# A change to a kernel

A Trainium2 kernel in raw Bass. Each change is traced through the code before it is run; then its result is given, and at the end why.

## The inputs

From the reference program:

~~~python
D_MODEL = 1024
BATCH = 1
SEQ = 512
DEPTH = 2
N_MEM = 256
HEAD_DIM = 64
ROPE_DIM = HEAD_DIM // 4
ROPE_THETA = 500000.0
RMS_EPS = 1e-6
N_TOK_HEADS = 12
N_MEM_HEADS = 4
MIX_WIDTH = (N_TOK_HEADS + N_MEM_HEADS) * HEAD_DIM
MEM_Q = N_MEM_HEADS * HEAD_DIM
D_FF = ((8 * D_MODEL // 3 + 255) // 256) * 256
Q_BLOCK = 128
DSA_KV_RANK = 128
DSA_NOPE = HEAD_DIM - ROPE_DIM
IDX_HEADS = 8
IDX_DIM = 64
DSA_TOPK_MAX = 256
DSA_COLS = [N_TOK_HEADS * HEAD_DIM, DSA_KV_RANK, ROPE_DIM,
            IDX_HEADS * IDX_DIM, IDX_DIM, IDX_HEADS, MEM_Q]
NSA_GROUPS = 2
NSA_HPG = N_TOK_HEADS // NSA_GROUPS
CMP_LEN = 32
CMP_STRIDE = 16
CMP_HIDDEN = 128
SLC_LEN = 64
SLC_TOP_MAX = 16
WIN = 512
NSA_Q_BLOCK = 64
FORCE_SCORE = 1e9
NSA_KV = NSA_GROUPS * HEAD_DIM
NSA_COLS = [N_TOK_HEADS * HEAD_DIM, NSA_KV, NSA_KV, NSA_KV, NSA_KV, NSA_KV, NSA_KV,
            N_TOK_HEADS * 3, MEM_Q]
N_A = (DEPTH + 1) // 2
N_B = DEPTH // 2
N_MIXERS = 2
N_GLA_LAYERS = (DEPTH + 1) // 2
def setup_inputs(seed=0):
    out = dict(first_inputs(seed))
    for name, value in second_inputs(seed + 1).items():
        if name != "x":
            out[name + "_2"] = value
    return out
def setup_inputs(seed=0):
    import zlib
    import numpy as np
    out = dict(_drawn_inputs(seed))
    spreads = {}
    factors = {'mem_norm': 8.0,
     'dsa_ckv_norm': 4.453,
     'nsa_cmp_pos_k': 64.0,
     'gla_b_gate_up_2': 8.0,
     'swa_sinks_2': 8.0,
     'ffn_norm': 3.913,
     'nsa_cmp_pos_v': 5.606,
     'nsa_cmp_k_w1': 4.038,
     'nsa_cmp_k_w2': 3.84}
    for name, (base, spread) in spreads.items():
        noise = np.random.default_rng([zlib.crc32(name.encode()), seed]).standard_normal(out[name].shape)
        drawn = base * np.exp(spread * noise) if base else spread * noise
        out[name] = __import__('jax').numpy.asarray(drawn.astype(out[name].dtype))
    for name, factor in factors.items():
        out[name] = (out[name] * factor).astype(out[name].dtype)
    return out
~~~

## The kernel

This version passes the check below. Parts that the changes do not touch are left out, as marked.

~~~python
from contextlib import ExitStack
import numpy as np
import concourse.bass as bass
from concourse import mybir
F32 = mybir.dt.float32
F32R = mybir.dt.float32r
BF16 = mybir.dt.bfloat16
I32 = mybir.dt.int32
ALU = mybir.AluOpType
ACT = mybir.ActivationFunctionType
AX = mybir.AxisListType
P = 128
SEQ, D, N_MEM, DEPTH = 512, 1024, 256, 2
KT = D // P
TT = SEQ // P
HD, ROPE = 64, 16
# ... lines 17 to 113 left out
PER_PAIR = {n: 18 if n.startswith("nsa") else 8 for n, _ in UNITS}
# ... lines 115 to 117 left out
def attention_unit(kind, u):
    if kind.startswith("nsa"):
# ... lines 120 to 122 left out
def compressed(kind, u):
    return kind.startswith("nsa") and u % 9 == 0
def slot_of(kind, u):
    return u % (9 if kind.startswith("nsa") else 8)
def moved_by_vector(kind, u):
    return not kind.startswith(("nsa", "swa")) and u % 4 == 1
def bank_of(kind, u):
    return u % (3 if kind.startswith("nsa") else 4)
def attention_stream(eng, passes, begin, pair_of_heads):
    for n, (kind, pairs, pair) in enumerate(passes):
        per = PER_PAIR[kind]
# ... lines 134 to 139 left out
        def at(u):
            if u < per:
                return kind, pair, u, pairs - 1
            return (follow[0], follow[2], u - per, 0) if follow else None
        pair_of_heads(per, at)
def heads_before(kind, u):
    return 8 * int(kind[3]) + u // TT
def key_tiles(kind, qt, branch):
    if kind.startswith("mem"):
        return list(range(N_MEM // P))
    if kind.startswith("swa"):
        return [qt - 1, qt] if qt else [0]
    return list(range(qt + 1))
def program(nc, A):
    with ExitStack() as ctx:
# ... lines 155 to 187 left out
        rinv = sb("rinv", [P, 9])
# ... lines 189 to 192 left out
        root, inv_root = rinv[:, 0:TT], oscale[:, 0:TT]
# ... lines 194 to 196 left out
        prob, probT = tmp, sq
# ... lines 198 to 248 left out
            o_tok1 = sb("o_tok1", [P, TT, D], where=s)
            with ExitStack() as s2:
                cmp_w1 = [sb(f"cmp_w1{c}", [P, CMP_PAIRS, P], where=s2) for c in "kv"]
                cmp_x = [sb(f"cmp_x{c}", [P, CMP_PAIRS, 2, N_CMP], where=s2) for c in "kv"]
            q_nsa = sb("q_nsa", [P, TOK_HEADS, SEQ], F32R, s)
        with ExitStack() as s:
            gq = sb("gq", [P, 4, SEQ], where=s)
            gk = sb("gk", [P, 4, SEQ], where=s)
            gv = sb("gv", [P, TT, D], where=s)
            gsilu = sb("gsilu", [P, KT, SEQ], where=s)
            gla_mask = sb("gla_mask", [P, P], I32, s)
            k_inv = sb("k_inv", [P, 4, SEQ], where=s)
            decay = sb("decay", [P, 4, N_CHUNK], where=s)
            with ExitStack() as s2:
                glr = sb("glr", [P, SEQ], where=s2)
                w_gate = sb("w_gate", [16, 4 * P], where=s2)
                g_ab = sb("g_ab", [P, SEQ], where=s2)
                g_la = sb("g_la", [P, SEQ], where=s2)
                g_cum = sb("g_cum", [P, SEQ], where=s2)
                g_exp = sb("g_exp", [P, SEQ], where=s2)
                g_inv = sb("g_inv", [P, SEQ], where=s2)
                g_end = sb("g_end", [P, SEQ], where=s2)
                g_reset = sb("g_reset", [P, SEQ], where=s2)
            k_endT = sb("k_endT", [P, 2, TT, P], where=s)
            state = sb("state", [P, 2, N_CHUNK, 2 * P], where=s)
            attT = sb("attT", [P, 2, TT, P], where=s)
            g_o = [gk, k_inv]
        with ExitStack() as s:
            sq_q = sb("sq_q", [P, KT, SEQ], where=s)
            sk = sb("sk", [P, 2, SEQ], where=s)
            sv = sb("sv", [P, TT, P], where=s)
            k_swa = [sb(f"k_swa_{part}", [P, 2, SEQ], F32R, s) for part in ("hi", "lo")]
            q_swa = sb("q_swa", [P, 2 * SWA_PAIRS, SEQ], F32R, s)
            q_stage2 = sb("q_stage2", [P, 2, SEQ], F32R, s)
            rawmax = sb("rawmax", [P, 9], where=s)
            sinkexp = sb("sinkexp", [P, 9], where=s)
            sink_shift = sb("sink_shift", [P, 9], where=s)
            o_tok2 = sb("o_tok2", [P, TT, D], where=s)
        with ExitStack() as s:
            m = sb("m", [P, KT, SEQ], where=s)
            with ExitStack() as s2:
                gained = sb("gained", [P, KT // 2, SEQ], where=s2)
            mact_hi = sb("mact_hi", [P, HALF_FT, SEQ], F32R, s)
# ... lines 292 to 297 stand in the diff
        def state_bank(n):
            return bank[2 + n % 6][:, 0:2 * P]
        consts_in, mem_in, x_in = sem("consts_in"), sem("mem_in"), [sem("x_in0"), sem("x_in1")]
        cmp_in, gla_in = sem("cmp_in"), sem("gla_in")
        raw_loaded = [sem(f"raw_loaded{b}") for b in range(RAW)]
        hi_ready, lo_ready = sem("hi_ready"), sem("lo_ready")
        chunks_used = sem("chunks_used")
        small_done = sem("small_done")
        evacuated = [sem(f"evacuated{b}") for b in range(2)]
        consts_made = sem("consts_made")
        sq_done, sq_added = sem("sq_done"), sem("sq_added")
        h_made, h_rounded = sem("h_made"), sem("h_rounded")
        h_ready = [sem("h_ready_even"), sem("h_ready_odd")]
        diag_ready, root_ready = sem("diag_ready"), sem("root_ready")
        late_sum, late_inverse, swa_biased = sem("late_sum"), sem("late_inverse"), sem("swa_biased")
        act_made, act_rounded, act_ready = sem("act_made"), sem("act_rounded"), sem("act_ready")
        gain_made = sem("gain_made")
        gain_rounded, gain_split = sem("gain_rounded"), [sem("gain_split_even"), sem("gain_split_odd")]
        gained_sq_done, gained_sq_added = sem("gained_sq_done"), sem("gained_sq_added")
        x_normed, m_scaled = sem("x_normed"), sem("m_scaled")
        x_added = [sem("x_added_even"), sem("x_added_odd")]
        ckv_normed, roped = sem("ckv_normed"), sem("roped")
        idx_ready, idx_relu, idx_weighed = sem("idx_ready"), sem("idx_relu"), sem("idx_weighed")
        idx_added, idx_chain = sem("idx_added"), sem("idx_chain")
        dsa_masked = sem("dsa_masked")
        q_staged, pos0_staged = sem("q_staged"), sem("pos0_staged")
        q_rounded, q_split, k_rounded, k_split = sem("q_rounded"), sem("q_split"), sem("k_rounded"), sem("k_split")
        scores_ready, max_ready, probs_ready = sem("scores_ready"), sem("max_ready"), sem("probs_ready")
        transposed, pv_done, o_done = sem("transposed"), sem("pv_done"), sem("o_done")
        probT_ready = [sem("probT_ready0"), sem("probT_ready1")]
        rawmax_ready, sum_ready, rinv_ready = sem("rawmax_ready"), sem("sum_ready"), sem("rinv_ready")
        sink_shifted, sink_ready = sem("sink_shifted"), sem("sink_ready")
        oscale_ready = sem("oscale_ready")
        cat_rounded = sem("cat_rounded")
        cmp_built, gelu_done = sem("cmp_built"), sem("gelu_done")
        g_absed, g_logged, g_cummed, g_exped, g_ended, g_gated = (sem("g_absed"), sem("g_logged"), sem("g_cummed"),
                                                                  sem("g_exped"), sem("g_ended"), sem("g_gated"))
        g_diffed, gds_ready, state_made = sem("g_diffed"), sem("gds_ready"), sem("state_made")
        go_made, go_rounded, go_split = sem("go_made"), sem("go_rounded"), sem("go_split")
        std_ready = sem("std_ready")
        dve_step, act_step = sem("dve_step"), sem("act_step")
        relu_done, stored = sem("relu_done"), sem("stored")
        def col(name, k=0):
# ... lines 341 to 376 left out
        def both_heads(kind, j, tile):
            q = split_queries(kind)[0]
            for hh in range(2):
                rows, others = slice(HD * hh, HD * hh + HD), slice(HD - HD * hh, P - HD * hh)
# ... lines 381 to 404 left out
        def _(pool):
# ... lines 406 to 420 left out
            def stage(hh, kind, pair, u, i):
                rows = slice(HD * hh, HD * hh + HD)
# ... lines 423 to 430 left out
                if kind.startswith("nsa"):
# ... lines 432 to 434 left out
                q, head, _ = split_queries(kind)
                src = q[:, bass.ds(head + hh + 2 * i, 1), :].rearrange("p a n -> p (a n)")
# ... lines 437 to 440 left out
            def add_sink(kind, pair, u, i):
                head, four = heads_before(kind, u), slice(slot_of(kind, u), slot_of(kind, u) + TT)
                pool.wait_ge(sink_ready, head + 1 + 2 * i)
                nc.gpsimd.tensor_tensor(oscale[:, four], psum_p[:, four], sinkexp[:, four], ALU.add).then_inc(sum_ready, 1)
            def pair_of_heads(per, at):
                for hh in range(2):
                    half = range(hh * per // 2, (hh + 1) * per // 2)
                    if at(0)[0].startswith("swa"):
# ... lines 449 to 453 left out
            def add_normed(name):
# ... lines 455 to 458 left out
                for k in range(1, KT, 2):
                    pool.wait_ge(m_scaled, KT * b + k + 1)
                    nc.gpsimd.tensor_tensor(x[:, k, :], x[:, k, :], tmp[:, k % 2, :], ALU.add).then_inc(x_added[1], 1)
# ... lines 462 to 483 left out
            def index_scores(qt):
# ... lines 485 to 491 left out
                for h in range(IDX_HEADS):
# ... lines 493 to 496 left out
                    nc.gpsimd.tensor_tensor(tile, tile, weighed[c % 2][:, 0:n], ALU.add).then_inc(idx_added, 1)
# ... lines 498 to 524 left out
        def _(pe):
# ... lines 526 to 530 left out
            def three(out, w, xs, first, last, swap=False):
                (wh, wl), (xh, xl) = w, xs
                for n, (a, b) in enumerate(((wh, xh), (wh, xl), (wl, xh))):
                    if swap:
                        a, b = b, a
                    r = nc.tensor.matmul(out, a, b, start=first and n == 0, stop=last and n == 2)
# ... lines 537 to 549 left out
            def column_tile(name, hs=(h_hi, h_lo), n=SEQ, last=True, norm=None, cat=None):
# ... lines 551 to 553 left out
                for k in range(0 if norm else KT):
                    if cat == "gla":
                        pe.wait_ge(go_split, k + 1)
                    elif cat:
# ... lines 558 to 635 left out
            def scores(kind, pair, u, i):
                hh, qt, br = attention_unit(kind, u)
                per, o, l = PER_PAIR[kind], HD * hh, int(kind[3]) if kind[3:] else 0
                g = UNIT0[kind] + pair * per + u
                out = score_bank[bank_of(kind, u)]
                if u % (per // 2) == 0:
                    pe.wait_ge(q_staged, STAGED[kind] + 2 * pair + hh + 1 + 2 * i)
                pe.wait_ge(probs_ready, g - kind.startswith("swa") + per * i)
                if compressed(kind, u):
                    nc.tensor.matmul(out[:, 0:P], ident_b[:, :], masks_b[:, 2 * P:3 * P], start=True, stop=False)
                    for a in range(TT):
                        r = nc.tensor.matmul(out[:, 32 * a:32 * a + N_CMP], q_pos0[o:o + HD, a * P:(a + 1) * P],
                                             k_cmp[o:o + HD, l * N_CMP:(l + 1) * N_CMP], start=False, stop=a == TT - 1)
                    r.then_inc(scores_ready, 1)
                    return
                kts = key_tiles(kind, qt, br)
                n = len(kts) * P
                if kind.startswith("mem"):
                    nc.tensor.matmul(out[:, 0:n], q_plain[o:o + HD, qt * P:(qt + 1) * P], k_mem[o:o + HD, l, pair, :],
                                     start=True, stop=True).then_inc(scores_ready, 1)
                    return
                q = staged(kind)[:, hh, qt * P:(qt + 1) * P]
                if kind == "dsa":
                    ks, mask = [k[:, 0:n] for k in k_dsa], dsa_mask[:, qt, 0:n]
                elif kind.startswith("swa"):
                    ks, mask = [k[:, l, kts[0] * P:(qt + 1) * P] for k in k_swa], masks_b[:, 2 * P - n:2 * P]
                else:
                    ks, mask = [k[:, 2 * (br - 1) + l, 0:n] for k in k_nsa], masks_b[:, P:2 * P]
                for part, k in enumerate(ks):
                    nc.tensor.matmul(out[:, 0:n], q, k, start=part == 0, stop=False)
                m0 = n - P if kind.startswith("nsa") else 0
                nc.tensor.matmul(out[:, m0:n], ident_b[:, :], mask, start=False, stop=True).then_inc(scores_ready, 1)
            def transposes(kind, pair, u, i):
                _, qt, br = attention_unit(kind, u)
                per = PER_PAIR[kind]
                g = UNIT0[kind] + pair * per + u
                pe.wait_ge(probs_ready, g + 3 + per * i)
                pe.wait_ge(probT_ready[g % 2], g // 2 + 1 + per // 2 * i)
                for n in range(1 if compressed(kind, u) else len(key_tiles(kind, qt, br))):
                    r = nc.tensor.transpose(probT_bank[g % 2][:, n * P:(n + 1) * P], prob[:, g % 2, n * P:(n + 1) * P], ident[:, :])
                r.then_inc(transposed, 1)
            def values(kind, pair, u, i):
                hh, qt, br = attention_unit(kind, u)
# ... lines 679 to 685 stand in the diff
                    return
                kts = key_tiles(kind, qt, br)
                for n, kt in enumerate(kts):
                    if kind == "dsa":
                        v = dsa_v[:, kt, :]
                    elif kind.startswith("mem"):
                        v = v_mem[:, l, kt, (2 * pair + hh) * HD:(2 * pair + hh + 1) * HD]
                    elif kind.startswith("swa"):
# ... lines 694 to 700 stand in the diff
                    scores(*at(u))
                for u in range(2):
                    transposes(*at(u))
            def pair_of_heads(per, at):
                for u in range(per):
                    if at(u + 4):
                        scores(*at(u + 4))
                    if at(u + 2):
                        transposes(*at(u + 2))
                    values(*at(u))
            def concat(prefix, kind, units):
                o_tok = output_of(kind)
                pe.wait_ge(o_done, 2 + units)
                for j in range(KT):
                    name = f"{prefix}.{j}"
                    bank_free(JOB[name])
                    for a in range(TT):
                        r = nc.tensor.transpose(of(name)[:, a * P:(a + 1) * P], o_tok[:, a, j * P:(j + 1) * P], ident[:, :])
                    r.then_inc(small_done, 1)
            def up(prefix, tiles, norm):
                n0, t0 = JOB[f"{prefix}.0"], CHUNK[f"{prefix}.0"]
                with pe.Fori(0, tiles // 4) as i:
                    for u in range(4):
                        bank_free(n0 + u, 4, i)
                        chunk_ready(t0 + u, 4, i)
                        out = bank[(n0 + u) % 2][:, :]
                        if u == 0:
                            r = after_norm(out, t0 + u, (h_hi, h_lo), norm)
                        else:
                            for k in range(KT):
                                r = three(out, slot(t0 + u, k), (h_hi[:, k, :], h_lo[:, k, :]), k == 0, k == KT - 1)
                        r.then_inc(chunks_used, 1)
            def down(prefix, hi, lo, tiles, per_tile, step, before):
                n0, t0 = JOB[f"{prefix}.0"], CHUNK[f"{prefix}.0"]
                with pe.Fori(0, KT // step) as i:
                    for j in range(step):
                        bank_free(n0 + j, step, i)
                        for c in range(per_tile):
                            t = t0 + j * per_tile + c
                            chunk_ready(t, step * per_tile, i)
                            ks_ = min(KT, tiles - c * KT)
                            for k in range(ks_):
# ... lines 743 to 748 left out
            pe.sem_inc(pv_done, 2)
# ... lines 750 to 912 left out
            for stage, h in GLA_STAGES:
                if stage == "gate":
                    column_tile(f"gg{h}")
                elif stage == "scores":
                    pe.wait_ge(g_gated, 12)
                    gla_scores(h)
                elif stage == "outputs":
                    gla_outputs(h)
                elif stage == "sum":
                    gla_sum(h)
                elif stage == "norm":
# ... lines 924 to 955 left out
        def _(act):
# ... lines 957 to 979 left out
            def deviation(job, n=SEQ, scale=1.0):
                if job == "sum.final":
                    wait_evacuated(act, job)
                    nc.scalar.activation(rinv[:, 0:2 * TT], oscale[:, 0:2 * TT], ACT.Sqrt, bias=eps[:, 0:1]).then_inc(root_ready, 1)
# ... lines 984 to 1021 left out
            def exponentials(kind, pair, u, i):
                _, qt, br = attention_unit(kind, u)
                per = PER_PAIR[kind]
                g, s4 = UNIT0[kind] + pair * per + u, slot_of(kind, u)
                act.wait_ge(max_ready, g + 1 + per * i)
                act.wait_ge(transposed, g + 1 + per * i)
                if compressed(kind, u):
                    nc.scalar.activation(prob[:, g % 2, 0:P], c_shift[:, :, :].rearrange("p a c -> p (a c)"), ACT.Exp).then_inc(probs_ready, 1)
                    return
                n = P * len(key_tiles(kind, qt, br))
                nc.scalar.activation(prob[:, g % 2, 0:n], score_bank[bank_of(kind, u)][:, 0:n], ACT.Exp, bias=nmax[:, s4:s4 + 1],
                                     accum_out=psum_p[:, s4:s4 + 1]).then_inc(probs_ready, 1)
                if kind.startswith("swa") and u % TT == TT - 1:
                    four = slice(s4 - TT + 1, s4 + 1)
                    act.wait_ge(sink_shifted, heads_before(kind, u) + 1 + 2 * i)
                    nc.scalar.activation(sinkexp[:, four], sink_shift[:, four], ACT.Exp).then_inc(sink_ready, 1)
            def move_transposed(kind, pair, u, i):
                _, qt, br = attention_unit(kind, u)
                per = PER_PAIR[kind]
                g, n = UNIT0[kind] + pair * per + u, P if compressed(kind, u) else P * len(key_tiles(kind, qt, br))
                act.wait_ge(transposed, g + 3 + per * i)
                act.wait_ge(pv_done, g + 1 + per * i)
                nc.scalar.activation(probT[:, g % 2, 0:n], probT_bank[g % 2][:, 0:n], ACT.Copy).then_inc(probT_ready[g % 2], 1)
# ... lines 1045 to 1110 left out
            act.sem_inc(probs_ready, 2)
            act.sem_inc(probT_ready[0], 1)
            for part in range(2):
                half = slice(part * KT // 2, (part + 1) * KT // 2)
# ... lines 1115 to 1162 left out
            for l in range(DEPTH):
                if l == 1:
# ... lines 1165 to 1180 left out
                    move("cmp_hv", cmp_hv[:, :, :, 0:N_CMP], hidden.unsqueeze(2).to_broadcast([P, 2, TT, N_CMP]), ACT.Gelu_apprx_tanh)
                    move("cmp_k", k_cmp[:, :], of("cmp_k")[:, 0:2 * N_CMP])
                    product("cmp_v")
                    for a in range(TT):
                        rows = slice(32 * a, 32 * a + 32)
# ... lines 1186 to 1244 left out
            for stage, h in GLA_STAGES:
                if stage == "gate":
                    move(f"gg{h}", gsilu[:, h, :], func=ACT.Silu)
                elif stage == "scores":
                    name = f"gket{h}"
                    move(name, k_endT[:, h % 2, :, :], of(name)[:, :].rearrange("p (a n) -> p a n", a=TT))
                elif stage == "outputs":
# ... lines 1252 to 1258 left out
                elif stage == "sum":
                    deviation(f"gosum{h}", scale=float(KT // 2))
                elif stage == "split":
# ... lines 1262 to 1301 left out
        def _(dve):
# ... lines 1303 to 1309 left out
            def add_square(k, name, n=SEQ, per=0, i=0):
# ... lines 1311 to 1313 left out
                nc.vector.tensor_tensor(sqacc[:, 0:n], sqacc[:, 0:n], sq[:, k % 2, 0:n], ALU.add).then_inc(sq_added, 1)
            def roots_on_diagonal(job, n=SEQ):
                a = n // P
                if job[4:] in ROOTED:
                    wait_product(dve, job)
                    nc.vector.tensor_tensor(inv_root[:, :], of(job)[:, 0:TT], eps_out[:, :], ALU.add).then_inc(evacuated[JOB[job] % 2], 1)
# ... lines 1320 to 1323 left out
            def on_diagonal(by_token, a=TT):
                nc.vector.scalar_tensor_tensor(diag[:, 0:a * P].rearrange("p (a n) -> p a n", a=a), ident[:, :].unsqueeze(1).to_broadcast([P, a, P]),
                                               float(D), by_token[:, 0:a].unsqueeze(2).to_broadcast([P, a, P]), ALU.mult, ALU.mult).then_inc(diag_ready, 1)
            def roots_of_two_norms():
                job = "sum.final"
                wait_product(dve, job)
                step(nc.vector.tensor_scalar(mean_sq[:, :], of(job)[:, 0:TT], EPS, None, ALU.add))
                step(nc.vector.reciprocal(mean_sq[:, :], mean_sq[:, :]))
                nc.vector.tensor_copy(oscale[:, 0:TT], of(job)[:, 0:TT])
                nc.vector.tensor_tensor(oscale[:, TT:2 * TT], of(job)[:, TT:2 * TT], mean_sq[:, :], ALU.mult).then_inc(evacuated[JOB[job] % 2], 1)
                dve.wait_ge(root_ready, ROOTED.index("final") + 1)
                step(nc.vector.reciprocal(oscale[:, 0:2 * TT], rinv[:, 0:2 * TT]))
                step(nc.vector.tensor_tensor(mean_sq[:, :], oscale[:, 0:TT], oscale[:, TT:2 * TT], ALU.mult))
# ... lines 1337 to 1343 left out
            def norm(name, src, hi, lo, rstd, n=SEQ):
                b = NORMS.index(name)
                def whole(k):
                    if k >= 4:
                        dve.wait_ge(h_ready[k % 2], KT // 2 * b + k // 2 - 1)
                    nc.vector.scalar_tensor_tensor(norm_tile(k)[:, 0:n], src[:, k, :], both_gains[:, k:k + 1] if name == "mixpre0" else col(name, k),
                                                   rstd, ALU.mult, ALU.mult).then_inc(h_made, 1)
# ... lines 1351 to 1363 left out
            def rope(name):
# ... lines 1365 to 1368 left out
                nc.vector.tensor_tensor(t[:, 0, :], raw, rope_c[:, :], ALU.mult).then_inc(dve_step, 1)
# ... lines 1370 to 1372 left out
                nc.vector.tensor_tensor(t[:, 1, :], of(job)[:, :], rope_s[:, :], ALU.mult).then_inc(evacuated[JOB[job] % 2], 1)
                dve.wait_ge(dve_step, steps[0])
                wait_evacuated(dve, job)
                nc.vector.tensor_tensor(out, t[:, 0, :], t[:, 1, :], ALU.add).then_inc(roped, 1)
            def index_top(qt):
                n = (qt + 1) * P
                tile = score[:, qt % 2, 0:n]
                if qt:
# ... lines 1381 to 1384 left out
                    nc.vector.tensor_scalar(dsa_mask[:, qt, 0:n], tile, -2e38, NEG, ALU.is_gt, ALU.mult).then_inc(dsa_masked, 1)
                else:
                    nc.vector.tensor_copy(dsa_mask[:, 0, 0:P], masks[:, P:2 * P]).then_inc(dsa_masked, 1)
            def rest_of_queries(kind, j, tile):
                dve.wait_ge(q_rounded, 2 * (split_queries(kind)[2] + j) + 2)
                for part, hi, lo in both_heads(kind, j, tile):
                    nc.vector.tensor_tensor(lo, part, hi.bitcast(F32), ALU.subtract).then_inc(q_split, 1)
            def rest_of_keys(n, raw, hi, lo):
                dve.wait_ge(k_rounded, n + 1)
                nc.vector.tensor_tensor(lo, raw, hi.bitcast(F32), ALU.subtract).then_inc(k_split, 1)
            def maximum(kind, pair, u, i):
                _, qt, br = attention_unit(kind, u)
                per, group = PER_PAIR[kind], int(kind[3]) if kind[3:] else 0
                g, s4 = UNIT0[kind] + pair * per + u, slot_of(kind, u)
                dve.wait_ge(scores_ready, g + 1 + per * i)
                if compressed(kind, u):
                    src = score_bank[bank_of(kind, u)][:, 0:P].rearrange("p (a c) -> p a c", a=TT)
                    r0 = 2 * (6 * group + u // 9)
                    nc.vector.tensor_reduce(c_max[:, :, 0], src, AX.X, ALU.max).then_inc(rawmax_ready, 1)
                    dve.wait_ge(rawmax_ready, r0 + 1 + 4 * i)
                    nc.vector.tensor_scalar(c_max[:, :, 0], c_max[:, :, 0], NEG / 10, None, ALU.max).then_inc(rawmax_ready, 1)
                    dve.wait_ge(rawmax_ready, r0 + 2 + 4 * i)
                    nc.vector.tensor_tensor(c_shift[:, :, :], src, c_max[:, :, :].to_broadcast([P, TT, 32]), ALU.subtract).then_inc(max_ready, 1)
                    return
                src = score_bank[bank_of(kind, u)][:, 0:P * len(key_tiles(kind, qt, br))]
                if kind.startswith("swa"):
                    r0 = 24 + g - UNIT0["swa0"]
                    nc.vector.tensor_reduce(rawmax[:, s4:s4 + 1], src, AX.X, ALU.max, negate=True).then_inc(rawmax_ready, 1)
                    dve.wait_ge(rawmax_ready, r0 + 1 + per * i)
                    head = 8 * group + u // 4 + 2 * i
                    nc.vector.tensor_tensor(nmax[:, s4:s4 + 1], rawmax[:, s4:s4 + 1], nsinks[:, bass.ds(head, 1)], ALU.min).then_inc(max_ready, 1)
                    if u % TT == TT - 1:
                        four = slice(s4 - TT + 1, s4 + 1)
                        dve.wait_ge(max_ready, g + 1 + per * i)
                        nc.vector.tensor_scalar(sink_shift[:, four], nmax[:, four], sinks[:, bass.ds(head, 1)], None, ALU.add).then_inc(sink_shifted, 1)
                else:
                    nc.vector.tensor_reduce(nmax[:, s4:s4 + 1], src, AX.X, ALU.max, negate=True).then_inc(max_ready, 1)
            def move_transposed(kind, pair, u, i):
                _, qt, br = attention_unit(kind, u)
                per = PER_PAIR[kind]
                g, n = UNIT0[kind] + pair * per + u, P if compressed(kind, u) else P * len(key_tiles(kind, qt, br))
                dve.wait_ge(transposed, g + 3 + per * i)
                dve.wait_ge(pv_done, g + 1 + per * i)
                nc.vector.tensor_copy(probT[:, g % 2, 0:n], probT_bank[g % 2][:, 0:n]).then_inc(probT_ready[g % 2], 1)
            def output(kind, pair, u, i):
                hh, qt, br = attention_unit(kind, u)
# ... lines 1431 to 1437 stand in the diff
                else:
                    of_head = bass.ds(((6 if nsa else 8) * group + hh) * HD + P * i, HD)
                gate, gate2 = (bass.ds((6 * group + hh) * 3 + br + 6 * i, n) for n in (1, 2))
                r1 = g if g < UNIT0["nsa0"] else g - (UNIT0["mem1"] - UNIT0["nsa0"])
                if compressed(kind, u):
                    r0 = 6 * group + u // 9
                    dve.wait_ge(pv_done, g + 3 + per * i)
                    nc.vector.tensor_scalar(c_scale[:, :, 0], out[:, TT * HD:TT * HD + TT], 1e-30, None, ALU.max).then_inc(sum_ready, 1)
                    dve.wait_ge(sum_ready, r0 + 1 + 2 * i)
                    r2 = 10 * (3 * group) + 5 * (u // 9)
                    nc.vector.reciprocal(c_scale[:, :, 0], c_scale[:, :, 0]).then_inc(oscale_ready, 1)
                    dve.wait_ge(oscale_ready, 2 * r2 + 1 + 20 * i)
                    nc.vector.tensor_tensor(c_scale[:, :, :], c_scale[:, :, :], gates[:, :, gate], ALU.mult).then_inc(oscale_ready, 1)
                    dve.wait_ge(oscale_ready, 2 * r2 + 2 + 20 * i)
                    nc.vector.tensor_tensor(o_tok[:, :, of_head], out[:, 0:TT * HD].rearrange("p (a n) -> p a n", a=TT),
                                            c_scale[:, :, :].to_broadcast([P, TT, HD]), ALU.mult).then_inc(o_done, 1)
                    return
                dve.wait_ge(probs_ready, g + 3 + per * i)
                if swa:
                    if u % TT == 0:
                        head, four = heads_before(kind, u), slice(s4, s4 + TT)
                        dve.wait_ge(sum_ready, 12 + head + 1 + 2 * i)
                        nc.vector.reciprocal(rinv[:, four], oscale[:, four]).then_inc(rinv_ready, 1)
                        dve.wait_ge(rinv_ready, UNIT0["swa0"] - (UNIT0["mem1"] - UNIT0["nsa0"]) + head + 1 + 2 * i)
                    factor = rinv[:, s4:s4 + 1]
                elif not nsa:
                    nc.vector.reciprocal(rinv[:, s4:s4 + 1], psum_p[:, s4:s4 + 1]).then_inc(rinv_ready, 1)
                    dve.wait_ge(rinv_ready, r1 + 1 + per * i)
                    factor = rinv[:, s4:s4 + 1]
                else:
                    factor = oscale[:, s4:s4 + 1]
                    if br == 1:
                        r2 = 10 * (3 * group) + 5 * (u // 9) + (u % 9 + 1) // 2
                        dve.wait_ge(probs_ready, g + 4 + per * i)
                        nc.vector.reciprocal(rinv[:, s4:s4 + 2], psum_p[:, s4:s4 + 2]).then_inc(oscale_ready, 1)
                        dve.wait_ge(oscale_ready, 2 * r2 + 1 + 20 * i)
                        nc.vector.tensor_tensor(oscale[:, s4:s4 + 2], rinv[:, s4:s4 + 2], gates[:, qt, gate2], ALU.mult).then_inc(oscale_ready, 1)
                        dve.wait_ge(oscale_ready, 2 * r2 + 2 + 20 * i)
# ... lines 1476 to 1484 stand in the diff
                if moved_by_vector(at(1)[0], 1):
                    move_transposed(*at(1))
            def pair_of_heads(per, at):
                swa = at(0)[0].startswith("swa")
                for u in range(per):
                    if at(u + 4) and not (swa and u % TT == 1):
                        maximum(*at(u + 4))
                    if at(u + 5) and swa and u % TT == 0:
                        maximum(*at(u + 5))
                    if at(u + 2) and moved_by_vector(at(u + 2)[0], at(u + 2)[2]):
                        move_transposed(*at(u + 2))
                    output(*at(u))
            def concat(prefix, n):
                for j in range(KT):
                    name = f"{prefix}.{j}"
                    dve.wait_ge(cat_rounded, KT * n + j + 1)
                    nc.vector.tensor_tensor(h_lo[:, j, :], of(name)[:, :], h_hi[:, j, :].bitcast(F32), ALU.subtract).then_inc(evacuated[JOB[name] % 2], 1)
            def up_gated(l):
                n0, t0 = JOB[f"up{l}.0"], CHUNK[f"up{l}.0"]
                with dve.Fori(0, FT // 2) as i:
                    for f in range(2):
                        c = FT * l + f
                        b = n0 + 2 * f + 1
                        dve.wait_ge(chunks_used, t0 + 2 * f + 2 + 4 * i)
                        dve.wait_ge(evacuated[(b - 1) % 2], (b - 1) // 2 + 1 + 2 * i)
                        nc.vector.tensor_tensor(tmp[:, f, :], sq[:, f, :], bank[b % 2][:, :], ALU.mult).then_inc(act_made, 1)
                        dve.wait_ge(act_made, c + 1 + 2 * i)
                        dve.sem_inc(evacuated[b % 2], 1)
                        dve.wait_ge(act_rounded, c + 1 + 2 * i)
                        j = bass.ds(2 * i + f, 1)
                        nc.vector.tensor_tensor(act_lo[:, j, :].rearrange("p a n -> p (a n)"), tmp[:, f, :],
                                                act_hi[:, j, :].rearrange("p a n -> p (a n)").bitcast(F32), ALU.subtract).then_inc(act_ready, 1)
            def up_relu(l, half):
                n0, t0 = JOB[f"mup{l}{half}.0"], CHUNK[f"mup{l}{half}.0"]
                c0, r0 = 2 * FT + HALF_FT * (2 * l + half), HALF_FT * (2 * l + half)
                with dve.Fori(0, HALF_FT // 4) as i:
                    for f in range(4):
                        b = n0 + f
                        dve.wait_ge(relu_done, r0 + f + 1 + 4 * i)
                        nc.vector.tensor_tensor(tmp[:, f % 2, :], sq[:, f % 2, :], bank[b % 2][:, :], ALU.mult).then_inc(act_made, 1)
                        dve.wait_ge(act_made, c0 + f + 1 + 4 * i)
                        dve.sem_inc(evacuated[b % 2], 1)
                        dve.wait_ge(act_rounded, c0 + f + 1 + 4 * i)
                        j = bass.ds(4 * i + f, 1)
                        nc.vector.tensor_tensor(mact_lo[:, j, :].rearrange("p a n -> p (a n)"), tmp[:, f % 2, :],
                                                mact_hi[:, j, :].rearrange("p a n -> p (a n)").bitcast(F32), ALU.subtract).then_inc(act_ready, 1)
            def down(prefix, per_tile, step_, name, dst, add):
                n0, t0 = JOB[f"{prefix}.0"], CHUNK[f"{prefix}.0"]
                zero_sum(name)
                if name == "final":
                    nc.vector.memset(spare[:, :], 0.0).then_inc(gained_sq_added, 2)
                with dve.Fori(0, KT // step_) as i:
                    for j in range(step_):
                        b = bank[(n0 + j) % 2][:, :]
                        d = dst[:, bass.ds(step_ * i + j, 1), :].rearrange("p a n -> p (a n)")
                        dve.wait_ge(chunks_used, t0 + (j + 1) * per_tile + step_ * per_tile * i)
                        ins = nc.vector.tensor_tensor(d, d, b, ALU.add) if add else nc.vector.tensor_copy(d, b)
                        ins.then_inc(evacuated[(n0 + j) % 2], 1)
                        add_square(j, name, per=step_, i=i)
                        if name == "final":
                            dve.wait_ge(gained_sq_done, j + 1 + step_ * i)
                            dve.wait_ge(gained_sq_added, j + 2 + step_ * i)
                            nc.vector.tensor_tensor(spare[:, :], spare[:, :], tmp[:, j % 2, :], ALU.add).then_inc(gained_sq_added, 1)
            dve.sem_inc(o_done, 2)
# ... lines 1549 to 1558 left out
            of_final, of_next = (slice(GAINS.index(n) * KT, (GAINS.index(n) + 1) * KT) for n in ("final", "mixpre0"))
            nc.vector.tensor_tensor(both_gains[:, :], cols[:, of_final], cols[:, of_next], ALU.mult)
            nc.vector.tensor_copy(ident_b[:, :], ident[:, :])
            nc.vector.tensor_copy(masks_b[:, :], masks[:, :])
            nc.vector.tensor_scalar(nsinks[:, :], sinks[:, :], -1.0, None, ALU.mult).then_inc(consts_made, 1)
            index_top(0)
            rstd = inverse("ckvsum")
            nc.vector.scalar_tensor_tensor(ckv_n[:, :], ckv[:, :], col("ckv"), rstd, ALU.mult, ALU.mult).then_inc(ckv_normed, 1)
# ... lines 1567 to 1593 left out
            for l in range(DEPTH):
                if l == 1:
# ... lines 1596 to 1602 left out
                    for c, s_ in enumerate("kv"):
                        for g in range(2):
# ... lines 1605 to 1607 left out
                            for half in range(2):
                                rows = slice(HD * half, HD * half + HD)
                                tok = src[rows, half:half + 16 * (N_CMP - 1) + 2 * (CMP_PAIRS - 1) + 1]
                                out = cmp_x[c][rows, :, g, :]
                                pos = cmp_pos[c][rows, :].unsqueeze(2).to_broadcast([HD, CMP_PAIRS, N_CMP])
                                win = bass.AP(tok.tensor, tok.offset, [tok.ap[0], [2, CMP_PAIRS], [16, N_CMP]])
                                ins = nc.vector.tensor_tensor(out, win, pos, ALU.add)
# ... lines 1615 to 1631 left out
                for j in range(KT):
                    name = f"wo{l}.{j}"
                    wait_product(dve, name)
                    nc.vector.tensor_tensor(x[:, j, :], x[:, j, :], of(name)[:, :], ALU.add).then_inc(evacuated[JOB[name] % 2], 1)
# ... lines 1636 to 1646 left out
            for k in range(KT):
                nc.vector.scalar_tensor_tensor(x[:, k, :], x[:, k, :], col("final", k), of("inv.x")[:, :], ALU.mult, ALU.mult).then_inc(x_normed, 1)
# ... lines 1649 to 1652 left out
            for h in range(4):
                name = f"gz{h}"
                dve.wait_ge(g_absed, h + 1)
                nc.vector.tensor_scalar(g_la[:, :], of(name)[:, :], col(f"gla_b{h}"), 0.0, ALU.add, ALU.min).then_inc(evacuated[JOB[name] % 2], 1)
# ... lines 1657 to 1660 left out
                nc.vector.tensor_tensor_scan(g_cum[:, :], g_reset[:, :], g_la[:, :], 0.0, ALU.mult, ALU.add).then_inc(g_cummed, 1)
                dve.wait_ge(g_cummed, 2 * h + 2)
                cum = g_cum[:, :].rearrange("p (n c) -> p n c", c=GLA_CHUNK)
                last = cum[:, :, GLA_CHUNK - 1:GLA_CHUNK].to_broadcast([P, N_CHUNK, GLA_CHUNK])
# ... lines 1665 to 1668 left out
                nc.vector.scalar_tensor_tensor(gq[:, h, :], gq[:, h, :], float(P) ** -0.5, g_exp[:, :], ALU.mult, ALU.mult).then_inc(g_gated, 1)
                nc.vector.tensor_tensor(k_inv[:, h, :], gk[:, h, :], g_inv[:, :], ALU.mult).then_inc(g_gated, 1)
                dve.wait_ge(g_exped, 3 * h + 3)
                nc.vector.tensor_tensor(gk[:, h, :], gk[:, h, :], g_end[:, :], ALU.mult).then_inc(g_gated, 1)
# ... lines 1673 to 1675 left out
            def gla_scores(h):
                name = f"gatt{h}"
                wait_product(dve, name)
                nc.vector.copy_predicated(attT[:, h % 2, :, :], gla_mask[:, :].unsqueeze(1).to_broadcast([P, TT, P]),
                                          of(name)[:, :].rearrange("p (a n) -> p a n", a=TT)).then_inc(evacuated[JOB[name] % 2], 1)
                for n in range(N_CHUNK - 1):
# ... lines 1682 to 1685 left out
                    if n:
                        dve.wait_ge(state_made, (N_CHUNK - 2) * h + n)
                        ins = nc.vector.scalar_tensor_tensor(state[:, h % 2, n + 1, :], state[:, h % 2, n, :], decay[:, h, n:n + 1], state_bank(n),
                                                             ALU.mult, ALU.add)
# ... lines 1690 to 1695 left out
            def gla_norm(h):
                wait_product(dve, f"goinv{h}")
                rstd = of(f"goinv{h}")
                for j in range(2):
                    step(nc.vector.scalar_tensor_tensor(tmp[:, j, :], g_o[j][:, h, :], col(f"gla_n{j}"), rstd[:, :], ALU.mult, ALU.mult))
# ... lines 1701 to 1703 left out
                    nc.vector.tensor_tensor(gsilu[:, 2 * h + j, :], tmp[:, j, :], gsilu[:, 2 * h + j, :], ALU.mult).then_inc(go_made, 1)
# ... lines 1705 to 1709 left out
            for stage, h in GLA_STAGES:
                if stage == "scores":
                    gla_scores(h)
                elif stage == "sum":
                    roots_on_diagonal(f"gosum{h}")
                elif stage == "norm":
                    gla_norm(h)
                elif stage == "split":
                    gla_split(h)
            for l in range(DEPTH):
                if l == 1:
# ... lines 1721 to 1728 left out
                    def projected(name, n, out, bias, *scale):
                        wait_product(dve, name)
                        nc.vector.tensor_tensor(out, of(name)[:, :], spare[:, :], ALU.mult).then_inc(evacuated[JOB[name] % 2], 1)
                        wait_evacuated(dve, name)
                        nc.vector.tensor_scalar(out, out, bias, *(scale or [None]), *([ALU.add] + [ALU.mult] * len(scale))).then_inc(swa_biased, 1)
# ... lines 1734 to 1746 left out
                for j in range(KT):
# ... lines 1748 to 1751 left out
                    else:
                        ins = nc.vector.tensor_scalar(m[:, j, :], of(name)[:, :], col("swa_b_out", j), None, ALU.add)
                    ins.then_inc(evacuated[JOB[name] % 2], 1)
                    add_square(j, f"mixpost{l}")
                def add_normed(name):
# ... lines 1757 to 1759 left out
                    def scaled(k):
                        if b or k >= 2:
                            dve.wait_ge(x_added[k % 2], KT // 2 * b + k // 2)
                        nc.vector.scalar_tensor_tensor(tmp[:, k % 2, :], m[:, k, :], col(name, k), rstd, ALU.mult, ALU.mult).then_inc(m_scaled, 1)
                    def rest_of_gained(k):
                        dve.wait_ge(gain_rounded, KT * GAINED.index(follow) + k + 1)
                        nc.vector.scalar_tensor_tensor(h_lo[:, k, :], x[:, k, :], col(follow, k), h_hi[:, k, :].bitcast(F32),
                                                       ALU.mult, ALU.subtract).then_inc(gain_split[0], 1)
                    scaled(0)
                    for k in range(0, KT, 2):
                        scaled(k + 1)
                        dve.wait_ge(m_scaled, KT * b + k + 1)
                        nc.vector.tensor_tensor(x[:, k, :], x[:, k, :], tmp[:, 0, :], ALU.add).then_inc(x_added[0], 1)
# ... lines 1773 to 1781 left out
                for half in range(2):
                    up_relu(l, half)
                    if half:
                        wait_product(dve, f"sum.mlppre{l}")
                        nc.vector.tensor_scalar(mean_sq[:, :], of(f"sum.mlppre{l}")[:, 0:TT], EPS, None, ALU.add).then_inc(
                            evacuated[JOB[f"sum.mlppre{l}"] % 2], 1)
                        wait_evacuated(dve, f"sum.mlppre{l}")
                        step(nc.vector.scalar_tensor_tensor(eps_out[:, :], mean_sq[:, :], EPS, mean_sq[:, :], ALU.mult, ALU.mult))
# ... lines 1790 to 1808 left out
def weight_stream(v):
# ... lines 1810 to 1828 left out
    for l in range(DEPTH):
# ... lines 1830 to 1835 left out
        for half in range(2):
            f = slice(half * D_FF2 // 2, (half + 1) * D_FF2 // 2)
# ... lines 1838 to 1900 left out
~~~

## The check

Each version is built for the chip and then run in the instruction-level simulator with its race detector on. The run must end, and the outputs must be finite and agree with the reference within bounds. A version can fail by a data race, a semaphore race, a deadlock, NaN or inf, wrong values, a read of memory that it has not written, or a refusal by the build. The simulator fills memory that was never written with NaN and refuses most reads of bytes that still belong to an earlier tile.

## Change 1, to the kernel above

~~~diff
--- before.py
+++ after.py
@@ -292,6 +292,9 @@
             mact_lo = sb("mact_lo", [P, HALF_FT, SEQ], F32R, s)
         bank = [ctx.enter_context(nc.psum_tensor(f"bank{b}", [P, SEQ], F32)) for b in range(8)]
         score_bank, probT_bank, o_bank = bank[2:4] + bank[0:2], bank[4:6], bank[6:8]
+        def output_place(kind, g):
+            first = HD * (g // 2 % 2) if kind.startswith("swa") else 0
+            return o_bank[g % 2][:, first:first + HD]
         def index_bank(n):
             return bank[2 + n % 6]
         late_sum_bank, late_inverse_bank = bank[6], bank[7]
@@ -679,7 +682,7 @@
                 per, l = PER_PAIR[kind], int(kind[3]) if kind[3:] else 0
                 g = UNIT0[kind] + pair * per + u
                 pe.wait_ge(probT_ready[g % 2], g // 2 + 2 + per // 2 * i)
-                pe.wait_ge(o_done, g + 1 + per * i)
+                pe.wait_ge(o_done, g + 1 - 2 * kind.startswith("swa") + per * i)
                 if compressed(kind, u):
                     r = nc.tensor.matmul(o_bank[g % 2][:, 0:TT * HD + TT], probT[:, g % 2, 0:P], v_cmp[:, l, :], start=True, stop=True)
                     r.then_inc(pv_done, 1)
@@ -694,7 +697,7 @@
                         v = sv[:, kt, l * HD:(l + 1) * HD]
                     else:
                         v = v_nsa[:, kt, (br - 1) * P + l * HD:(br - 1) * P + (l + 1) * HD]
-                    r = nc.tensor.matmul(o_bank[g % 2][:, 0:HD], probT[:, g % 2, n * P:(n + 1) * P], v, start=n == 0, stop=n == len(kts) - 1)
+                    r = nc.tensor.matmul(output_place(kind, g), probT[:, g % 2, n * P:(n + 1) * P], v, start=n == 0, stop=n == len(kts) - 1)
                 r.then_inc(pv_done, 1)
             def attention_begin(at):
                 for u in range(4):
@@ -1431,7 +1434,7 @@
                 per, o_tok, group = PER_PAIR[kind], output_of(kind), int(kind[3]) if kind[3:] else 0
                 g, s4 = UNIT0[kind] + pair * per + u, slot_of(kind, u)
                 nsa, swa = kind.startswith("nsa"), kind.startswith("swa")
-                out = o_bank[g % 2]
+                out = o_bank[g % 2] if compressed(kind, u) else output_place(kind, g)
                 if kind.startswith("mem"):
                     c = (TOK_HEADS + 2 * pair + hh) * HD
                     of_head = slice(c, c + HD)
@@ -1476,9 +1479,9 @@
                 dve.wait_ge(pv_done, g + 3 + per * i)
                 if nsa:
                     dve.wait_ge(o_done, g + 2 + per * i)
-                    nc.vector.scalar_tensor_tensor(o_tok[:, qt, of_head], out[:, 0:HD], factor, o_tok[:, qt, of_head], ALU.mult, ALU.add).then_inc(o_done, 1)
+                    nc.vector.scalar_tensor_tensor(o_tok[:, qt, of_head], out, factor, o_tok[:, qt, of_head], ALU.mult, ALU.add).then_inc(o_done, 1)
                 else:
-                    nc.vector.tensor_scalar(o_tok[:, qt, of_head], out[:, 0:HD], factor, None, ALU.mult).then_inc(o_done, 1)
+                    nc.vector.tensor_scalar(o_tok[:, qt, of_head], out, factor, None, ALU.mult).then_inc(o_done, 1)
             def attention_begin(at):
                 for u in range(4):
                     maximum(*at(u))
~~~

### Trace

1. The diff, hunk by hunk.
- Hunk 1 adds `output_place(kind, g)`: bank `o_bank[g % 2]` (`bank[6]` or `bank[7]`), columns `first:first + HD`, with `first = HD * (g // 2 % 2)` for swa and 0 otherwise.
- Hunk 2, PE `values`: the `o_done` wait drops by 2 for swa kinds, to `g - 1 + per * i`.
- Hunk 3, PE `values`: the probability-times-value matmul writes `output_place(kind, g)` in place of `o_bank[g % 2][:, 0:HD]`.
- Hunk 4, DVE `output`: `out` is the whole bank for compressed units and `output_place` for the rest.
- Hunk 5, DVE `output`: both final reads take `out` in place of `out[:, 0:HD]`.

2. Non-swa kinds. With `first = 0` the place is `o_bank[g % 2][:, 0:64]`, the same pattern as before on both engines. `kind.startswith("swa")` is False, so the wait stays `g + 1 + per * i`. The compressed branch reads `out[:, TT * HD:TT * HD + TT]` and `out[:, 0:TT * HD]`, and there `out` is still the whole bank. For dsa, nsa and mem the instruction stream is unchanged.

3. Operands. The swa place is columns 0:64 or 64:128 of a 512-column fp32 bank, bytes 0 to 255 or 256 to 511 per partition, inside one bank. TensorE writes PSUM and VectorE reads it as its one PSUM tensor input; `factor` is an SBUF pointer scalar. No allocation is added.

4. Do writer and reader agree on the place? Both compute `g = UNIT0[kind] + pair * per + u` and call the same function. With `per = 8` for swa, a loop step of `per * i` leaves `g % 2` and `g // 2 % 2` unchanged, so the static place holds for every trip. The first matmul of unit g has `start=n == 0` and overwrites its 64 columns before `pv_done` lets VectorE read them, so the new columns 64:128 are written before their first read.

5. Counting `o_done`. `dve.sem_inc(o_done, 2)` seeds 2, and each `output` adds 1. With G = `g + per * i` as the running unit number, `o_done` is G + 3 once output G has finished. This fits `concat`, which waits for `2 + units`, and the nsa wait `g + 2 + per * i`, which names output G-1. The old wait G + 1 therefore meant output G-2 finished, and G-2 is the previous user of bank `G % 2`. The new wait G - 1 means only that output G-4 has finished.

6. The swa units by hand. `UNIT0` is defined in lines left out; write U for `UNIT0["swa0"]` and take U as a multiple of 4 for the table. Another residue only relabels banks and halves.
- G = U: bank 6, columns 0:64, waits for output U-4.
- G = U+1: bank 7, columns 0:64, waits for output U-3.
- G = U+2: bank 6, columns 64:128, waits for output U-2.
- G = U+3: bank 7, columns 64:128, waits for output U-1.
- G = U+4: bank 6, columns 0:64, waits for output U.
- Middle, G = U+10 (u = 2, second pair): bank 6, columns 64:128, waits for output U+6.
- Last unit of a pair, u = 7: bank 7, columns 64:128, waits for the output of u = 3.

Byte reuse is covered: G and G-4 share the bytes, and that read is waited for. But `values` G writes the same bank, on all 128 partitions, that `output` G-2 reads, and the `o_done` wait no longer names G-2.

7. Does that matter when the columns are disjoint? The Trainium skill, page "PSUM — Partial Sum Buffer", states that a TensorE write and a VectorE read on one bank and quadrant collide even at disjoint columns, that the hardware does not arbitrate, and that guards must go by bank and quadrant rather than by address. So `values` G needs some order after `output` G-2.

8. Does another wait supply it? `values` G also waits `probT_ready[g % 2] >= g // 2 + 2`, the move of unit G's transposed probabilities. `moved_by_vector` is False for swa, so ScalarE's `move_transposed` makes that increment, after `transposed >= g + 3` and `pv_done >= g + 1`. Both are TensorE increments: transposes G and `values` G-2.
`transposes` G waits `probs_ready >= g + 3`, which is `exponentials` G. That waits `max_ready >= g + 1`, which is VectorE's `maximum` G. In the DVE `pair_of_heads`, `maximum(at(u + 4))` is issued at trip u, before `output(u)`, so `maximum` G stands at trip G-4 or G-5, ahead of `output` G-4.
On TensorE, trip G issues `scores` G+4 and `transposes` G+2 before `values` G. `transposes` G+2 needs `exponentials` G+2 and so `maximum` G+2, issued at DVE trip G-2 (or G-3 where `u % TT == 0` pulls it forward) before `output` G-2. `scores` G+4 waits `probs_ready >= g + 3` for swa, seeded by 2, which is `exponentials` G+1, earlier still; its `q_staged` wait fires only at `u % 4 == 0`. No printed chain reaches `output` G-2.

9. Can ScalarE run ahead far enough to pull in a later maximum? The ScalarE `pair_of_heads` loop is left out, so its order is not visible. The nearest candidate is `exponentials` G+3 issued before the move of G. That needs `transposed >= G + 4`, which is transposes G+1, and `maximum` G+3, which normally sits at DVE trip G-1, behind `output` G-2. Such an order could hide the gap for some units. For units with `u % 4 == 2`, `maximum` G+3 has index 1 mod 4 and is issued by `maximum(*at(u + 5))` at trip G-2, before `output` G-2, so that link is absent there. `exponentials` G+4 needs `scores` G+4 and `maximum` G+4 at DVE trip G, which follows `output` G-1; that output needs only `values` G-1, so such an order is not excluded by a cycle, but it is unseen and the verdict rests on the printed waits.

10. A concrete case: u = 2 of the first swa pair. `output` U waits `sum_ready`, then `reciprocal`, then `rinv_ready`, since `u % TT == 0`. That chain needs `exponentials` U+3, `sinkexp` on ScalarE and `add_sink` on GpSimd, so the read of bank 6 columns 0:64 comes late. Meanwhile `values` U+2 needs only `o_done >= U + 1`, met already, and writes bank 6 columns 64:128 with nothing ordering it against that read.

11. Remaining places. `start=True` in unit G clears the written-bits of the whole bank, but unit G-2's group ended earlier on TensorE, whose matmuls complete in program order, and its data stays readable, so values are not altered by the bits. The wait is lowered, so it adds no cycle. `o_done` is incremented only by VectorE, so the lower threshold names one increment. At the entry to swa, unit U relies on earlier outputs having finished, which the intervening `concat` wait on `o_done` covers.

12. Weighing. Addresses, shapes and initialisation hold, and there is no deadlock. The one fault is the loosened `o_done` wait: TensorE's write for unit G and VectorE's read for unit G-2 fall on the same PSUM bank and quadrants with no printed order, most plainly at u = 2. The doubts are the unseen ScalarE loop and whether the detector tracks banks rather than bytes. The forecast is a data race in the form of a PSUM bank conflict in the first swa pass.

Verdict before the run: it fails with a data race (chance of passing: 17 in 100).

### Result

The version failed with a data race.

~~~text
PsumBankConflict: PSUM bank conflict (core 0): DVE READ(bank6) and the earlier PE WRITE(bank6) both use PSUM bank 6, partitions 0-31, and nothing orders them: the earlier instruction is PE instruction #9253 and engine DVE is only synchronized with PE instructions through #9243.
Prior Instruction I-8054 :  PE Matmult out=[dt.float32@bank6_set+64:[[512, 128], [1, 64]]] in=[dt.float32@sv_set+256:[[512, 128], [1, 64]], dt.float32@sq_set+128:[[1024, 128], [1, 128]]] start_tensor_calc=False stop_tensor_calc=True tile_size=(128, 128) tile_position=(0, 0)  update:S[pv_done]++1
Current Instruction I-16325 : DVE TensorScalarPtr out=[dt.float32@o_tok2_set:R[DVE_tmp_16323][[4096, 128], [1, 64]]] in=[dt.float32@bank6_set:[[512, 128], [1, 64]], dt.float32@rinv_set:[[9, 128], [1, 1]]] op0=AluOpType.mult reverse0=False op1=AluOpType.bypass reverse1=False apply_transpose=False is_tensor_scalar_addr=False is_scalar_tensor_tensor=False is_tensor_tensor_scan=False negate_second_output=False  update:S[o_done]++1
~~~

## Why change 1 failed

Another version passed the same check. Against the failing version (the hunks that bear on the fault; one other is left out):

~~~diff
--- before.py
+++ after.py
@@ -292,9 +292,10 @@
             mact_lo = sb("mact_lo", [P, HALF_FT, SEQ], F32R, s)
         bank = [ctx.enter_context(nc.psum_tensor(f"bank{b}", [P, SEQ], F32)) for b in range(8)]
         score_bank, probT_bank, o_bank = bank[2:4] + bank[0:2], bank[4:6], bank[6:8]
-        def output_place(kind, g):
-            first = HD * (g // 2 % 2) if kind.startswith("swa") else 0
-            return o_bank[g % 2][:, first:first + HD]
+        def output_place(kind, u, g):
+            if kind.startswith("swa"):
+                return o_bank[g // TT % 2][:, HD * (u % TT):HD * (u % TT + 1)]
+            return o_bank[g % 2][:, 0:HD]
         def index_bank(n):
             return bank[2 + n % 6]
         late_sum_bank, late_inverse_bank = bank[6], bank[7]
@@ -682,7 +683,10 @@
                 per, l = PER_PAIR[kind], int(kind[3]) if kind[3:] else 0
                 g = UNIT0[kind] + pair * per + u
                 pe.wait_ge(probT_ready[g % 2], g // 2 + 2 + per // 2 * i)
-                pe.wait_ge(o_done, g + 1 - 2 * kind.startswith("swa") + per * i)
+                if not kind.startswith("swa"):
+                    pe.wait_ge(o_done, g + 1 + per * i)
+                elif u % TT == 0:
+                    pe.wait_ge(o_done, g - 2 + per * i)
                 if compressed(kind, u):
                     r = nc.tensor.matmul(o_bank[g % 2][:, 0:TT * HD + TT], probT[:, g % 2, 0:P], v_cmp[:, l, :], start=True, stop=True)
                     r.then_inc(pv_done, 1)
@@ -697,7 +701,7 @@
                         v = sv[:, kt, l * HD:(l + 1) * HD]
                     else:
                         v = v_nsa[:, kt, (br - 1) * P + l * HD:(br - 1) * P + (l + 1) * HD]
-                    r = nc.tensor.matmul(output_place(kind, g), probT[:, g % 2, n * P:(n + 1) * P], v, start=n == 0, stop=n == len(kts) - 1)
+                    r = nc.tensor.matmul(output_place(kind, u, g), probT[:, g % 2, n * P:(n + 1) * P], v, start=n == 0, stop=n == len(kts) - 1)
                 r.then_inc(pv_done, 1)
             def attention_begin(at):
                 for u in range(4):
@@ -1434,7 +1438,7 @@
                 per, o_tok, group = PER_PAIR[kind], output_of(kind), int(kind[3]) if kind[3:] else 0
                 g, s4 = UNIT0[kind] + pair * per + u, slot_of(kind, u)
                 nsa, swa = kind.startswith("nsa"), kind.startswith("swa")
-                out = o_bank[g % 2] if compressed(kind, u) else output_place(kind, g)
+                out = o_bank[g // TT % 2] if swa else o_bank[g % 2]
                 if kind.startswith("mem"):
                     c = (TOK_HEADS + 2 * pair + hh) * HD
                     of_head = slice(c, c + HD)
@@ -1455,15 +1459,21 @@
                     nc.vector.tensor_tensor(o_tok[:, :, of_head], out[:, 0:TT * HD].rearrange("p (a n) -> p a n", a=TT),
                                             c_scale[:, :, :].to_broadcast([P, TT, HD]), ALU.mult).then_inc(o_done, 1)
                     return
-                dve.wait_ge(probs_ready, g + 3 + per * i)
                 if swa:
-                    if u % TT == 0:
-                        head, four = heads_before(kind, u), slice(s4, s4 + TT)
+                    four = slice(s4 - TT + 2, s4 + 2) if u % TT == TT - 2 else slice(s4 - TT + 1, s4 + 1)
+                    head = heads_before(kind, u)
+                    if u % TT == TT - 2:
                         dve.wait_ge(sum_ready, 12 + head + 1 + 2 * i)
                         nc.vector.reciprocal(rinv[:, four], oscale[:, four]).then_inc(rinv_ready, 1)
+                    if u % TT == TT - 1:
                         dve.wait_ge(rinv_ready, UNIT0["swa0"] - (UNIT0["mem1"] - UNIT0["nsa0"]) + head + 1 + 2 * i)
-                    factor = rinv[:, s4:s4 + 1]
-                elif not nsa:
+                        dve.wait_ge(pv_done, g + 3 + per * i)
+                        nc.vector.tensor_tensor(o_tok[:, :, of_head], out[:, 0:TT * HD].rearrange("p (a n) -> p a n", a=TT),
+                                                rinv[:, four].rearrange("p (a b) -> p a b", b=1).to_broadcast([P, TT, HD]),
+                                                ALU.mult).then_inc(o_done, TT)
+                    return
+                dve.wait_ge(probs_ready, g + 3 + per * i)
+                if not nsa:
                     nc.vector.reciprocal(rinv[:, s4:s4 + 1], psum_p[:, s4:s4 + 1]).then_inc(rinv_ready, 1)
                     dve.wait_ge(rinv_ready, r1 + 1 + per * i)
                     factor = rinv[:, s4:s4 + 1]
~~~

Write U for `UNIT0["swa0"]`. The PE operands (`bank6_set+64`, `sv_set+256`, `sq_set+128`) fit the second matmul of `values` at u = 2 of swa0. The DVE operands (bank 6 columns 0:64, `rinv` slot 0) fit `output` at u = 0, likely in the first pair.

`o_done` starts at 2 and reaches G + 3 when output G ends. The original wait `g + 1 + per * i` named output G-2, the bank's previous reader. The lowered wait, `g + 1 - 2 * kind.startswith("swa")`, names only G-4. `output` U waits `pv_done` for `values` U alone, so I-8054 and I-16325 share bank 6 unordered.

The rule comes from the Trainium skill, "PSUM — Partial Sum Buffer", and the message agrees: two engines are ordered by bank and quadrant, disjoint columns included.

The passing version cures the fault. Four units fill one bank, `o_bank[g // TT % 2]`. One read follows `pv_done >= g + 3` of the fourth unit and adds `TT` to `o_done`. At `u % TT == 0` the PE waits `o_done >= g - 2`, which is (g - 5) + 3: the read of that bank's previous four units.

On a chip (not run), an overlap in time raises `PSUM_COLLISION` and can corrupt the read.

The trace in hindsight. Steps 5 to 7 decided it, and step 10's pair fits the message.

- Step 8, "which is `exponentials` G+1": `probs_ready` starts at 2, so G + 3 names `exponentials` G.
- Step 9, "needs only `values` G-1": that output also waits `probs_ready`, and `sum_ready` and `rinv_ready` at `u % TT == 0`.
- Step 9, "not excluded by a cycle": it is excluded. `exponentials` G+4 waits `transposed` for `transposes` G+2, which waits `probT_ready` for the move of G, so ScalarE cannot issue `exponentials` G+4 before that move.
- Step 10, "needs only `o_done >= U + 1`": `values` U+2 also waits `probT_ready[0]`.

None of these alters the finding. The result settles step 12's doubts: the detector tracks banks, and ScalarE's loop did not order this pair. It also fits step 6's assumed residue of U. Step 9 and step 11's `concat` claim rested on left-out lines.

To carry over. When a change splits a PSUM bank into column ranges and lowers the TensorE wait on the reader's semaphore, recount which read the new threshold names. It must be the last VectorE read of that bank and quadrant or a later one, not only the last of those columns, unless another wait or a barrier already orders TensorE after that read, or that read itself waits for TensorE's write.
